# A change to a kernel

A Trainium2 kernel in raw Bass. Each change is traced through the code before it is run; then its result is given, and at the end why.

## The inputs

From the reference program:

~~~python
D_MODEL = 1024
BATCH = 1
SEQ = 1024
DEPTH = 1
MIX_WIDTH = D_MODEL // 2
HG_KEY_DIM = 128
HG_HEADS = MIX_WIDTH // HG_KEY_DIM
HG_VAL_DIM = MIX_WIDTH // HG_HEADS
HG_KEY_WIDTH = HG_HEADS * HG_KEY_DIM
HG_WIDTH = HG_HEADS * HG_VAL_DIM
HG_CHUNK = 64
DIFF_HEAD_DIM = 64
DIFF_HEADS = MIX_WIDTH // (2 * DIFF_HEAD_DIM)
DIFF_QK_WIDTH = DIFF_HEADS * 2 * DIFF_HEAD_DIM
DIFF_V_WIDTH = DIFF_HEADS * 2 * DIFF_HEAD_DIM
Q_BLOCK = 128
IN_WIDTH = 2 * HG_KEY_WIDTH + 2 * HG_WIDTH + 2 * DIFF_QK_WIDTH + 2 * DIFF_V_WIDTH + 2 * D_MODEL
RMS_EPS = 1e-6
kernel_name = "hybrid_hgrn2_diffattn_gated_block"
_drawn_inputs = setup_inputs
def setup_inputs(seed: int = 0) -> dict:
    key = jax.random.key(seed)
    ks = jax.random.split(key, 20)
    f32 = jnp.float32
    n = lambda k, shape, s: jax.random.normal(k, shape, f32) * s
    return {
        "x": n(ks[0], (BATCH, SEQ, D_MODEL), 1.0),
        "c": n(ks[1], (BATCH, D_MODEL), 1.0),
        "w_ada": n(ks[2], (DEPTH, D_MODEL, 3 * D_MODEL), D_MODEL ** -0.5),
        "b_ada": n(ks[3], (DEPTH, 3 * D_MODEL), 0.01),
        "g_pre": 1.0 + n(ks[4], (DEPTH, D_MODEL), 0.02),
        "g_post": 1.0 + n(ks[5], (DEPTH, D_MODEL), 0.02),
        "w_in": n(ks[6], (DEPTH, D_MODEL, IN_WIDTH), D_MODEL ** -0.5),
        "lb_logits": n(ks[7], (DEPTH + 1, HG_KEY_WIDTH), 0.5),
        "hg_norm_gain": 1.0 + n(ks[8], (DEPTH, HG_WIDTH), 0.02),
        "lambda_q1": n(ks[9], (DEPTH, DIFF_HEAD_DIM), 0.1),
        "lambda_k1": n(ks[10], (DEPTH, DIFF_HEAD_DIM), 0.1),
        "lambda_q2": n(ks[11], (DEPTH, DIFF_HEAD_DIM), 0.1),
        "lambda_k2": n(ks[12], (DEPTH, DIFF_HEAD_DIM), 0.1),
        "diff_norm_gain": 1.0 + n(ks[13], (DEPTH, DIFF_V_WIDTH), 0.02),
        "w_branch_a": n(ks[14], (DEPTH, HG_WIDTH, D_MODEL), HG_WIDTH ** -0.5),
        "w_branch_b": n(ks[15], (DEPTH, DIFF_V_WIDTH, D_MODEL), DIFF_V_WIDTH ** -0.5),
        "w_out": n(ks[16], (DEPTH, D_MODEL, D_MODEL), D_MODEL ** -0.5),
    }
def setup_inputs(seed=0):
    import zlib
    import numpy as np
    out = dict(_drawn_inputs(seed))
    spreads = {}
    factors = {'b_ada': 3.826,
     'g_pre': 3.243,
     'g_post': 13.595,
     'hg_norm_gain': 31.342,
     'lambda_q1': 27.691,
     'lambda_k1': 41.558,
     'lambda_k2': 37.352,
     'diff_norm_gain': 38.007,
     'lambda_q2': 8.0}
    for name, (base, spread) in spreads.items():
        noise = np.random.default_rng([zlib.crc32(name.encode()), seed]).standard_normal(out[name].shape)
        drawn = base * np.exp(spread * noise) if base else spread * noise
        out[name] = __import__('jax').numpy.asarray(drawn.astype(out[name].dtype))
    for name, factor in factors.items():
        out[name] = (out[name] * factor).astype(out[name].dtype)
    return out
~~~

## The kernel

This version passes the check below. Parts that the changes do not touch are left out, as marked.

~~~python
from contextlib import ExitStack
import numpy as np
import concourse.bass as bass
from concourse import mybir
ALU = mybir.AluOpType
ACT = mybir.ActivationFunctionType
AX_X = mybir.AxisListType.X
F32 = mybir.dt.float32
F32R = mybir.dt.float32r
I32 = mybir.dt.int32
P = 128
D = 1024
S = 1024
KT = D // P
NT = S // P
HALF = 512
HEADS = 4
MIX = 512
LEVELS = [1, 2, 4, 8, 16, 32, 64]
EPS = 1e-6
# ... lines 21 to 25 left out
RS = 2.0 ** -12
OVER = P / (RS * 2.0 ** 128)
RS_HALF = 2.0 ** -6
SCRATCH = 1024
BASE = {"q": 0, "f": 512, "i": 1024, "hg": 1536, "dq": 2048, "dk": 2560, "dv": 3072, "dg": 3584,
        "ma": 4096, "mb": 5120}
PAIRS = [("f", "q"), ("i", "hg"), ("dv", "dq"), ("dk", "dg")]
GROUPS = 4 * (HEADS + 2)
# ... lines 34 to 39 stand in the diff
def tile_of(g, j):
    r, pair = divmod(g, 4)
    if r < HEADS:
        return PAIRS[pair][j], r
    return ("ma" if r == HEADS else "mb"), 2 * pair + j
def at_product(r, kind_pair, x):
    return PROD * (4 * r + kind_pair) + x
def use(n):
    return n - 6
def slot(v):
    return v % 4 if v < 8 else (v - 8) % 3
def ring_at(v):
    return v - 3 if v < 11 else v - 2
def high_on_act(g):
    return g >= 2
def act_highs(v):
    return v - use(2 * PROD)
def pool_highs(v):
    return v
def act_reads(n):
    return sum((m % PROD) in COPIED for m in range(n + 1))
def dve_reads(n):
    return sum((m % PROD) in ADDED for m in range(2 * PROD, n + 1))
# ... lines 63 to 77 left out
CLIPA_AT, SQA_AT, OVERA_AT, ROOTA_AT, FINA_AT = (58, 59), (59, 60), (63, 70), (73, 73), (75, 76)
GATEA_AT, MULA_AT = (25, 28), (26, 29)
GATEA_0, MULA_0 = (30, 33), (31, 34)
# ... lines 81 to 87 stand in the diff
    for h in range(HEADS):
        s = m - ROUND_SLOTS * (h + 1)
        for name, at in (("dvt", DVT_AT), ("ssb", SSB_AT)):
            out += [(name, h, z) for z in range(2) if s == at[z]]
        for p, i in enumerate(ROWS):
# ... lines 93 to 96 left out
            out += [("tr", h, 2 * i + half) for half, at in enumerate(TR_AT[p]) if s == at]
    for h in range(HEADS):
# ... lines 99 to 116 left out
    return sum(x[0] in names for x in ORDER[:AT[u]])
def y_act(u):
    return before(u, [k for k, e in BANK_Y.items() if e == "act"])
def y_dve(u):
    return before(u, [k for k, e in BANK_Y.items() if e == "dve"])
# ... lines 122 to 129 left out
def build(nc, x, c, w_ada, b_ada, g_pre, g_post, w_in, lb_logits, hg_norm_gain, lambda_q1, lambda_k1,
          lambda_q2, lambda_k2, diff_norm_gain, w_branch_a, w_branch_b, w_out, out):
    ctx = ExitStack()
    with ctx:
        BLOCK = 4096
        START = SCRATCH + 128
        def block_at(name, at, n=1, dt=F32, shape=None):
            return nc.alloc_sbuf_tensor_at(name, shape or [P, int(n * 1024)], dt, offset=START + int(at * BLOCK))
        b_hi = [block_at(f"b_hi{m}", 4 * m, 2, F32R) for m in range(PROD)]
        b_lo = [block_at(f"b_lo{m}", 4 * m + 2, 2, F32R) for m in range(PROD)]
        b_raw = [block_at(f"b_raw{m}", 4 * m + 2, 2) for m in range(PROD)]
# ... lines 141 to 149 left out
        w_hi = [block_at(f"w_hi{n}", 32 + n, 0.5, F32R) for n in range(4)]
        w_lo = [block_at(f"w_lo{n}", 32.5 + n, 0.5, F32R) for n in range(4)]
        w_sum = [block_at(f"w_sum{n}", 32.5 + n, 0.5) for n in range(3)]
# ... lines 153 to 175 left out
        vec_rows = block_at("vec_rows", 52, 1, F32, [P, P])
        lam_in = block_at("lam_in", 52.5, 0.5, F32, [P, 4, 64])
        ada_g = [block_at(f"ada_g{n}", 47 + n) for n in range(4)]
# ... lines 179 to 202 stand in the diff
            small_at[0] += 4 * ((n + 7) // 8 * 8)
            return t
        ident = small("ident", P)
        causal = small("causal", P)
        ones = small("ones", P)
# ... lines 208 to 227 left out
        ss_o, r_o, t_o = col(NT), col(NT), col(1)
        assert used[0] <= 256
        o_dram = [nc.dram_tensor(f"o_kept{b}", [HEADS, P, S], F32).ap() for b in "ab"]
        pj = [ctx.enter_context(nc.psum_tensor(f"pj{n}", [P, HALF], F32)) for n in range(2)]
        sp = ctx.enter_context(nc.psum_tensor("sp", [P, 2, 1024], F32))
        bx = ctx.enter_context(nc.psum_tensor("bx", [P, HALF], F32))
        by = ctx.enter_context(nc.psum_tensor("by", [P, HALF], F32))
        def sem(name):
            return ctx.enter_context(nc.semaphore(name))
# ... lines 237 to 259 left out
        s_t1, s_t2, s_t3, s_t4 = sem("s_t1"), sem("s_t2"), sem("s_t3"), sem("s_t4")
        s_bhi = [sem(f"s_bhi{m}") for m in range(PROD)]
        s_blo = [sem(f"s_blo{m}") for m in range(PROD)]
        s_wq = [[sem(f"s_wq{z}_{m}") for m in range(4)] for z in range(2)]
        s_whi = sem("s_whi")
        s_whj = sem("s_whj")
        s_wsum = sem("s_wsum")
        s_wlo = sem("s_wlo")
        s_first = sem("s_first")
        s_proj = sem("s_proj")
        s_pja = sem("s_pja")
        s_pjd = sem("s_pjd")
# ... lines 272 to 276 left out
        s_unit = {n: sem("s_u_" + n) for n in ("ssa", "pv", "tr", "ssb", "vt", "lev", "kt", "dvt", "st", "o", "br", "qk")}
# ... lines 278 to 295 left out
        s_olo = [sem(f"s_olo{b}") for b in "ab"]
        s_wb = [sem(f"s_wb{z}") for z in range(2)]
        s_wbhi = sem("s_wbhi")
# ... lines 299 to 321 stand in the diff
        x_v = x[0]
        out_v = out[0]
        nc_ok = nc.allow_non_contiguous_dma(reason="columns of small vectors")
        ctx.enter_context(nc_ok)
        block = ctx.enter_context(nc.Block())
        mod_bank = sp[:, 1, HALF:2 * HALF]
        br_banks = [by, bx, sp[:, 1, 0:HALF], sp[:, 1, HALF:2 * HALF]]
        first_banks = [[by[:, :], bx[:, :]], [pj[0][:, :], pj[1][:, :]],
                       [sp[:, 0, 0:HALF], sp[:, 0, HALF:2 * HALF]], [sp[:, 1, 0:HALF], mod_bank]]
        XT_BANKS = [0, 1, 2, 3, 4, 5, 6, 0, 4, 5, 6, 4, 5, 6, 4, 5]
        xt_bank = [[first_banks[j][th] for th in range(2) for j in range(4)][n] for n in XT_BANKS]
        def part(t, n):
            return t[:, n * HALF:(n + 1) * HALF]
        def home(g, j, half):
            name, n = tile_of(g, j)
# ... lines 337 to 342 stand in the diff
                eng.wait_ge(s_unit["dvt"], 2 * HEADS)
            elif e == 5:
                eng.wait_ge(s_unit["ssa"], 2 * HEADS)
            elif e in (3, 7):
                eng.wait_ge(s_oah, 2 * HEADS)
        @block.sync
        def _(sp_):
            def load_w(g):
                for m in range(4):
                    j, kh = divmod(m, 2)
# ... lines 353 to 356 left out
            def load_wb(m):
# ... lines 358 to 360 left out
                src = (w_branch_a if b == 0 else w_branch_b)[0].rearrange("(k p) n -> p k n", p=P)
# ... lines 362 to 384 left out
            for g in range(2, GROUPS):
# ... lines 386 to 400 left out
                if pair == 1 and 2 <= r <= HEADS + 1:
                    sp_.wait_ge(s_obh, 2 * (r - 1))
                    sp_.dma_start(o_dram[1][r - 2], ob[:, :]).then_inc(s_kept[1], 16)
            for b in range(2):
                sp_.wait_ge(s_kept[b], 16 * HEADS)
            sp_.wait_ge(s_wlo, use(PROD * (GROUPS - 1)))
            load_wb(0)
            load_wb(1)
            sp_.wait_ge(s_proj, use(STEPS - PROD + M1) + 1)
            for h in range(HEADS):
                sp_.dma_start(o_raw[0][h][:, :], o_dram[0][h]).then_inc(s_or[0], 16)
# ... lines 412 to 439 stand in the diff
        N_CONST = 10 + 2 + 6 + 6
        @block.gpsimd
        def _(pool):
            def select(view, pattern, base, mult, fill, op=ALU.is_ge):
                pool.affine_select(out=view, in_=view, compare_op=op, fill=fill, base=base,
                                   pattern=pattern, channel_multiplier=mult).then_inc(s_const, 1)
                done[0] += 1
            done = [0]
            for t, v in [(ident, 0.0), (causal, 0.0), (ones, 1.0)] + [(m, 1.0) for m in masks] + [(sc, 0.0)]:
                pool.memset(t[:, :], v).then_inc(s_const, 1)
                done[0] += 1
# ... lines 451 to 458 left out
            sums = [0]
# ... lines 460 to 465 left out
            def ring_free(v):
                if v >= 4:
                    pool.wait_ge(s_proj, ring_at(v))
# ... lines 469 to 485 left out
            def weights(g, m):
# ... lines 487 to 496 left out
                elif m == M6:
                    s2 = w_sum[slot(v)]
# ... lines 499 to 512 left out
            for v in range(8):
                kh, j = divmod(v, 4)
                ring_free(v)
                pool.wait_ge(s_wq[j // 2][2 * (j % 2) + kh], 16)
                split(v, 0, w_raw[j // 2][2 * (j % 2) + kh])
            first_sum(2)
            for g in range(2, GROUPS):
                for m in range(PROD):
                    weights(g, m)
                if g + 1 < GROUPS:
                    first_sum(g + 1)
            def wb_low(m):
                z = m % 2
                if m < 2:
                    pool.wait_ge(s_kept[0], 16 * HEADS)
# ... lines 528 to 551 stand in the diff
                name, h, n = u
                if name in BANK_X:
                    if x_act(u):
# ... lines 555 to 560 left out
                if name == "qk":
# ... lines 562 to 567 left out
                    for c0 in range(0, w, HALF):
                        c1_ = min(c0 + HALF, w)
                        for m in range(2):
                            rows = slice(64 * m, 64 * m + 64)
                            last = pe.matmul(sp[:, m, c0:c1_], dq[rows, i * P:(i + 1) * P], dk[rows, c0:c1_],
# ... lines 573 to 576 left out
                if name == "tr":
                    i, half = divmod(n, 2)
                    pe.wait_ge(s_comb, row_no(h, i) + 1)
                    for kk in range(4 * half, min(i + 1, 4 * half + 4)):
                        last = pe.transpose(bx[:, (kk % 4) * P:(kk % 4 + 1) * P], p0[i % 2][:, kk * P:(kk + 1) * P],
                                            ident[:, :])
                elif name == "pv":
                    i = n
                    pe.wait_ge(s_xa, x_act(("tr", h, 2 * i + (i >= 4))) + 1)
                    for kk in range(i + 1):
                        last = pe.matmul(by[:, 0:P], va_tok[:, kk * P:(kk + 1) * P], at[:, kk * P:(kk + 1) * P],
# ... lines 588 to 699 left out
            for j in range(4):
                if j == 3:
                    pe.wait_ge(s_mod, len(PIECES))
                for kk in range(4):
                    if j == 0:
                        pe.wait_ge(s_bl, 4 + kk + 1)
                    last = first_product(j, 0, 1, kk)
                last.then_inc(s_proj, 1)
            for j, th in ((0, 0), (1, 0), (0, 1), (1, 1)):
                pe.wait_ge(s_wlo, 5 + j)
                for kk in range(4):
                    if j == 0:
                        pe.wait_ge(s_bl, 8 + 4 * th + kk + 1)
                    last = first_product(j, 1, th, kk)
                last.then_inc(s_proj if th else s_first, 1)
            for n in range(16):
# ... lines 716 to 721 left out
                last = first_product(j, 1, th, kk)
                if kk == 3:
                    last.then_inc(s_proj if th else s_first, 1)
            def product(n, half):
                g, m = divmod(n, PROD)
                v = use(n)
                if half == 0:
                    if n in (2 * PROD, 2 * PROD + 1):
                        pe.wait_ge(s_pja, 4)
                    elif (n - 2) % PROD in COPIED:
                        pe.wait_ge(s_pja, act_reads(n - 2))
                    else:
                        pe.wait_ge(s_pjd, dve_reads(n - 2))
# ... lines 735 to 740 stand in the diff
                    bank, wh, wl = pj[n % 2], w_hi[slot(v)][:, ks], w_lo[slot(v)][:, ks]
                    pe.matmul(bank[:, :], wh, part(b_hi[m], kk), start=(fresh and kk == 0), stop=False, skip_group_check=True)
                    pe.matmul(bank[:, :], wh, part(b_lo[m], kk), start=False, stop=False, skip_group_check=True)
                    last = pe.matmul(bank[:, :], wl, part(b_hi[m], kk), start=False, stop=(kk == 3), skip_group_check=True)
                if half == 1:
                    last.then_inc(s_proj, 1)
            for m in range(4 * PROD, SLOTS):
                if m == 53:
                    pe.wait_ge(s_agd, KT)
                    for e in range(KT):
                        last = pe.matmul(bx[:, e:e + 1], acc_g[:, e * P:(e + 1) * P], ones[:, 0:1], start=True, stop=True)
# ... lines 752 to 757 left out
            def branch(n):
                b, mh = divmod(n, 2 * KT)
                m, half = divmod(mh, 2)
                bank = br_banks[n % 4]
# ... lines 762 to 772 left out
                for h in range(HEADS):
                    pe.wait_ge(s_olo[b], h + 1)
                    hs = slice(h * P, (h + 1) * P)
                    os_ = slice(h * S + half * HALF, h * S + (half + 1) * HALF)
                    pe.matmul(bank[:, :], wb_hi[z][:, hs], o_hi[b][:, os_], start=(h == 0), stop=False)
                    pe.matmul(bank[:, :], wb_hi[z][:, hs], o_lo[b][:, os_], start=False, stop=False)
                    last = pe.matmul(bank[:, :], wb_lo[z][:, hs], o_hi[b][:, os_], start=False, stop=(h == HEADS - 1))
                last.then_inc(s_unit["br"], 1)
            for n in range(4 * KT):
                branch(n)
                if n == 16:
                    pe.wait_ge(s_pja, act_reads(STEPS - 1))
                    pe.wait_ge(s_pjd, dve_reads(STEPS - 1))
                    for e in range(KT):
# ... lines 787 to 818 stand in the diff
            for v in (c, b_ada, g_pre, g_post, hg_norm_gain, diff_norm_gain, lb_logits):
                rows = v.rearrange("a (k p) -> (a k) p", p=P)
                act.dma_start(vec_rows[row:row + rows.shape[0], :], rows).then_inc(s_small, 16)
                row += rows.shape[0]
            def square(t):
# ... lines 824 to 826 left out
                act.activation(sq_x[:, :], x_in[:, t * D:(t + 1) * D], ACT.Square,
                               accum_out=ss_x[:, t:t + 1]).then_inc(s_ssx, 1)
# ... lines 829 to 840 left out
            def affine(e):
                kh, th, kk = e // 8, e // 4 % 2, e % 4
# ... lines 843 to 846 left out
            def block_high(e):
                kh, th, kk = e // 8, e // 4 % 2, e % 4
# ... lines 849 to 898 left out
            def sum_high(m, raw):
                act.activation(b_hi[m][:, :], raw[:, :], ACT.Copy).then_inc(s_bhi[m], 1)
            def event(n):
                g, m = divmod(n, PROD)
                r = g // 4
                if m not in COPIED:
                    return
                act.wait_ge(s_proj, use(n) + 1)
                bank = pj[n % 2]
                if m == M1:
                    if g > 2:
                        act.wait_ge(s_pjd, dve_reads(n - PROD + M7 - M1))
                    act.activation(snap_a[:, :], bank[:, :], ACT.Copy).then_inc(s_pja, 1)
                elif m == M6:
                    if g > 2:
                        act.wait_ge(s_pjd, dve_reads(n - PROD + M3 - M6))
                    act.activation(snap_b[:, :], bank[:, :], ACT.Copy).then_inc(s_pja, 1)
# ... lines 916 to 921 stand in the diff
                    if name == "q":
                        act.wait_ge(s_unit["o"], 2 * r)
                    elif name == "hg" and r:
                        act.wait_ge(s_oah, 2 * r)
                    elif name == "dq" and r:
                        act.wait_ge(s_unit["qk"], 16 * r)
                    elif name == "dq":
                        act.wait_ge(s_bl, 16)
                    elif name == "dg" and r:
                        act.wait_ge(s_obh, 2 * r)
                    elif name == "dg":
                        act.wait_ge(s_t3, 1)
                    elif name == "ma":
                        y_free(act, e)
                    elif name == "mb":
                        act.wait_ge(s_obh, 2 * HEADS)
                    act.activation(dst, bank[:, :], ACT.Sigmoid if name == "mb" else ACT.Copy).then_inc(s_pja, 1)
# ... lines 939 to 944 left out
            def forget(r, half):
# ... lines 946 to 951 left out
                else:
                    bank = first_banks[0][half]
# ... lines 954 to 1053 left out
            for m in range(2 * PROD, SLOTS + 2):
# ... lines 1055 to 1106 left out
                if m in SUM_HIGH_AT:
# ... lines 1108 to 1112 left out
                    elif e == M7:
                        act.wait_ge(s_t3, 1)
                    else:
                        act.wait_ge(s_t4, 1)
                    sum_high(e, b_raw[e])
# ... lines 1118 to 1120 left out
                if m == 2 * (STEPS - PROD + M2 + 3):
                    o_high(0)
                if m == 2 * (STEPS - PROD + M7 + 2):
# ... lines 1124 to 1165 stand in the diff
            seq = [0]
            def then(ins):
                seq[0] += 1
                ins.then_inc(s_dv, 1)
                dve.wait_ge(s_dv, seq[0])
# ... lines 1171 to 1173 left out
            dve.tensor_tensor(lb_diff, lb_raw[:, 0:HEADS], lb_raw[:, HEADS:2 * HEADS], ALU.subtract).then_inc(s_lb, 1)
            dve.wait_ge(s_sigc, 1)
            then(dve.tensor_tensor(c_silu, c_col, c_sig, ALU.mult))
# ... lines 1177 to 1256 left out
            def sum_low(m, raw):
                dve.wait_ge(s_bhi[m], 1)
                dve.tensor_tensor(b_lo[m][:, :], raw[:, :], b_hi[m][:, :].bitcast(F32), ALU.subtract).then_inc(s_blo[m], 1)
# ... lines 1260 to 1262 left out
            def event(n):
                g, m = divmod(n, PROD)
                r = g // 4
                if m not in ADDED:
# ... lines 1267 to 1272 stand in the diff
                elif name == "q":
                    dve.wait_ge(s_unit["o"], 2 * r)
                elif name == "i" and r:
                    dve.wait_ge(s_unit["dvt"], 2 * r)
                elif name == "i":
                    dve.wait_ge(s_blo[M6], 1)
                elif name == "dv":
                    dve.wait_ge(s_unit["vt"], 2 * (r + 1))
                elif name == "dq" and r:
                    dve.wait_ge(s_unit["qk"], 16 * (r - 1) + 8)
                elif name == "dk" and r:
                    dve.wait_ge(s_unit["qk"], 16 * r)
                elif name in ("dq", "dk"):
                    dve.wait_ge(s_bl, 16)
                elif name == "hg" and r:
                    dve.wait_ge(s_oah, 2 * r)
                elif name == "dg" and r:
                    dve.wait_ge(s_obh, 2 * (r - 1) + 1)
                elif name == "dg":
                    dve.wait_ge(s_t3, 1)
                elif name == "ma":
                    y_free(dve, e)
                elif name == "mb":
                    dve.wait_ge(s_obh, 2 * HEADS)
                dve.wait_ge(s_proj, use(n) + 1)
                dve.wait_ge(s_pja, act_reads({M2: n - 1, M7: n - 1, M3: n - 3}[m]))
                dve.tensor_tensor(home(g, j, half), pj[n % 2][:, :], snap[:, :], ALU.add).then_inc(s_pjd, 1)
# ... lines 1300 to 1313 left out
            def unit(u):
# ... lines 1315 to 1323 left out
                elif name == "lev":
                    dve.wait_ge(s_unit["lev"], 8 * h + n + 1)
                    if n == 0:
                        if h:
                            dve.wait_ge(s_unit["o"], 2 * h)
                        for z in range(2):
# ... lines 1330 to 1333 left out
                            ins = dve.tensor_tensor(dst, src, eye.to_broadcast([64, NT, 64]), ALU.mult)
# ... lines 1335 to 1356 left out
                elif name == "st":
# ... lines 1358 to 1362 left out
                    for cc in range(4 * n, min(4 * n + 4, NT - 1)):
# ... lines 1364 to 1366 left out
                        else:
                            ins = dve.scalar_tensor_tensor(out=dst, in0=st[:, (cc - 1) * P:cc * P], scalar=f128_[:, cc:cc + 1],
# ... lines 1369 to 1404 left out
            for m in range(2 * PROD, SLOTS + 2):
# ... lines 1406 to 1451 left out
                if m == 61:
                    dve.wait_ge(s_lame, 1)
                    then(dve.tensor_tensor(neg_lam, lam_exp[:, 1:2], lam_exp[:, 0:1], ALU.subtract))
                    then(dve.tensor_scalar(neg_lam, neg_lam, -LAM_INIT, None, ALU.add))
                if m == 54:
                    dve.wait_ge(s_gps, 1)
                    then(dve.tensor_tensor(gate_col, bx[:, 0:KT], b_gate, ALU.add))
                    dve.tensor_tensor(gate_col, gate_col, post_col, ALU.mult).then_inc(s_gp, 1)
# ... lines 1460 to 1469 stand in the diff
                if n == 0:
                    dve.wait_ge(s_ms, 25)
                elif n == 2 * KT:
                    dve.wait_ge(s_ms, 28)
                    dve.wait_ge(s_pja, act_reads(STEPS - 1))
                dve.wait_ge(s_unit["br"], n + 1)
                bank = br_banks[n % 4]
                if b == 0:
                    dve.tensor_tensor(part(y[m], half), bank[:, :], part(y[m], half), ALU.mult).then_inc(s_bro, 1)
# ... lines 1479 to 1517 stand in the diff
    import concourse.bacc as bacc
    from concourse.bass_utils import run_bass_kernel_spmd
    nc = bacc.Bacc("TRN2", target_bir_lowering=False, num_devices=1, dynamic_dma_scratch_size=SCRATCH)
    arrays, args = {}, []
    for name in _INS:
        a = np.ascontiguousarray(inputs[name])
        arrays[f"in_{name}"] = a
        args.append(nc.dram_tensor(f"in_{name}", a.shape, mybir.dt.from_np(a.dtype), kind="ExternalInput").ap())
    out = nc.dram_tensor("out_x", inputs["x"].shape, F32, kind="ExternalOutput").ap()
# ... lines 1527 to 1529 left out
~~~

## The check

Each version is built for the chip and then run in the instruction-level simulator with its race detector on. The run must end, and the outputs must be finite and agree with the reference within bounds. A version can fail by a data race, a semaphore race, a deadlock, NaN or inf, wrong values, a read of memory that it has not written, or a refusal by the build. The simulator fills memory that was never written with NaN and refuses most reads of bytes that still belong to an earlier tile.

## Change 1, to the kernel above

~~~diff
--- before.py
+++ after.py
@@ -34,6 +34,8 @@
 PROD = 7
 STEPS = GROUPS * PROD
 ROUND = 4 * PROD
+PAIRS_OUT = NT // 2
+END = STEPS + PAIRS_OUT * PROD
 M1, M2, M6, M5, M7, M3, M4 = range(PROD)
 COPIED = (M1, M6, M5, M4)
 ADDED = (M2, M7, M3)
@@ -81,7 +83,6 @@
 SUM_HIGH_AT = {16: M6, 20: M5, 24: M7, 28: M4}
 SUM_LOW_AT = {17: M6, 21: M5, 26: M7, 30: M4}
 EVICT_AT = {19: (2, 0), 23: (2, 1), 27: (3, 0), 29: (3, 1)}
-Y_LOW_POOL = [0, 2, 4]
 PIECES = [(0, 2), (2, 4), (4, 8)]
 def units(m):
     out = []
@@ -179,24 +180,20 @@
         acc_g = block_at("acc_g", 53)
         Y_AT = [36, 38, 40, 41, 43, 37, 39, 42]
         y = [block_at(f"y{m}", Y_AT[m]) for m in range(KT)]
-        y_lo = [block_at(f"y_lo{m}", Y_AT[m], 1, F32R) for m in range(KT)]
         sb = [block_at(f"sb{m}", 44 + m) for m in range(KT)]
-        y_hi = [block_at(f"y_hi{m}", 44 + m, 1, F32R) for m in range(KT)]
+        y_all = block_at("y_all", 44, 8)
         o_raw = [[block_at(f"o_raw{b}{h}", (0, 12)[b] + h) for h in range(HEADS)] for b in range(2)]
         o_hi = [block_at(f"o_hi{b}", (4, 16)[b], 4, F32R) for b in range(2)]
         o_lo = [block_at(f"o_lo{b}", (8, 20)[b], 4, F32R) for b in range(2)]
         wb_raw = [block_at(f"wb_raw{z}", 28 + z / 2, 0.5) for z in range(2)]
         wb_hi = [block_at(f"wb_hi{z}", 29 + z / 2, 0.5, F32R) for z in range(2)]
         wb_lo = [block_at(f"wb_lo{z}", 52 + z / 2, 0.5, F32R) for z in range(2)]
-        WO_RAW = [24, 25, 26, 27, 12, 13, 14, 15]
-        WO_HI = [0, 1, 2, 3, 4, 5, 6, 7]
-        wo_raw = [block_at(f"wo_raw{m}", WO_RAW[m]) for m in range(KT)]
-        wo_lo = [block_at(f"wo_lo{m}", WO_RAW[m], 1, F32R) for m in range(KT)]
-        wo_hi = [block_at(f"wo_hi{m}", WO_HI[m], 1, F32R) for m in range(KT)]
-        gp_row = block_at("gp_row", 8)
-        res = [block_at(f"res{n}", 9 + n) for n in range(2)]
-        sq_o = block_at("sq_o", 11)
-        y2n = [block_at(f"y2n{n}", 20 + n) for n in range(2)]
+        wo_12 = block_at("wo_12", 24, 2)
+        wo_22 = block_at("wo_22", 30, 2)
+        gp_row = block_at("gp_row", 53)
+        sq_o = block_at("sq_o", 28)
+        rows_o = [[block_at(f"rows_o{z}{j}", 36 + 2 * z + j) for j in range(2)] for z in range(2)]
+        res = [block_at(f"res{n}", 40 + n) for n in range(4)]
         small_at = [START + 54 * BLOCK + 2048]
         def small(name, n, dt=F32):
             t = nc.alloc_sbuf_tensor_at(name, [P, n], dt, offset=small_at[0])
@@ -299,23 +296,18 @@
         s_wblo = sem("s_wblo")
         s_bro = sem("s_bro")
         s_ysum = sem("s_ysum")
-        s_wo = [sem(f"s_wo{n}") for n in range(KT)]
-        s_wohi = sem("s_wohi")
-        s_wolo = sem("s_wolo")
-        s_yhi = sem("s_yhi")
-        s_ylo, s_ylop = sem("s_ylo"), sem("s_ylop")
+        s_wo = [sem(f"s_wo{n}") for n in range(4)]
         s_agl = [sem(f"s_agl{n}") for n in range(4)]
         s_agd = sem("s_agd")
         s_gpr = sem("s_gpr")
         s_gps = sem("s_gps")
         s_gp = sem("s_gp")
         s_gb = sem("s_gb")
-        s_y2 = sem("s_y2")
         s_y2s = sem("s_y2s")
         s_ro = sem("s_ro")
         s_rsqo = sem("s_rsqo")
         s_y2f = sem("s_y2f")
-        s_xr = [sem(f"s_xr{n}") for n in range(2)]
+        s_xr = [sem(f"s_xr{n}") for n in range(4)]
         s_fin, s_finp = sem("s_fin"), sem("s_finp")
         s_out = [sem(f"s_out{n}") for n in range(2)]
         w_in_v = w_in[0].rearrange("(k p) n -> p k n", p=P)
@@ -337,6 +329,11 @@
             buf = {"f": f, "q": q, "i": stage, "hg": gate_a, "dq": dq, "dk": dk, "dv": stage, "dg": gate_b,
                    "ma": y[n % KT], "mb": sb[n % KT]}[name]
             return part(buf, half)
+        def y_tile(j, kh, t):
+            v = y_all[:, :].rearrange("p (k n) -> p k n", k=KT)
+            return v[:, 4 * kh:4 * kh + 4, (t + 4 * j) * P:(t + 4 * j + 1) * P]
+        def in_four(t):
+            return t.rearrange("p (k n) -> p k n", k=4)
         def y_free(eng, e):
             eng.wait_ge(s_unit["o"], 2 * HEADS)
             if e == 4:
@@ -412,28 +409,37 @@
             sp_.wait_ge(s_proj, use(STEPS - PROD + M5) + 1)
             for h in range(HEADS):
                 sp_.dma_start(o_raw[1][h][:, :], o_dram[1][h]).then_inc(s_or[1], 16)
+            def load_wo(n, dst, kh, nh):
+                src = w_out[0, kh * HALF:(kh + 1) * HALF, nh * HALF:(nh + 1) * HALF].rearrange("(k p) n -> p k n", p=P)
+                sp_.dma_start(in_four(dst[:, :]), src).then_inc(s_wo[n], 16)
+            def load_res(i):
+                t, j = divmod(i, 2)
+                sp_.dma_start(res[i % 4][:, :], x_v[(t + 4 * j) * P:(t + 4 * j + 1) * P, :]).then_inc(s_xr[i % 4], 16)
+            sp_.wait_ge(s_olo[0], HEADS)
+            load_wo(0, b_raw[M1], 0, 0)
             sp_.wait_ge(s_proj, use(STEPS - 1) + 1)
-            for kk in range(4):
-                sp_.dma_start(wo_raw[kk][:, :], w_out[0, kk * P:(kk + 1) * P, :]).then_inc(s_wo[kk], 16)
+            load_wo(1, wo_12, 0, 1)
+            sp_.wait_ge(s_wlo, use(STEPS - 1) + 1)
+            load_wo(2, wo_22, 1, 1)
             for m in range(2, 2 * KT):
                 load_wb(m)
-                if m == 4:
-                    sp_.wait_ge(s_olo[1], HEADS)
-                if 4 <= m < 8:
-                    sp_.dma_start(wo_raw[m][:, :], w_out[0, m * P:(m + 1) * P, :]).then_inc(s_wo[m], 16)
-            for t in range(NT):
-                if t == 0:
+                if m == 10:
                     sp_.wait_ge(s_unit["br"], 16)
-                if t >= 2:
-                    sp_.wait_ge(s_fin, t - 1)
-                sp_.dma_start(res[t % 2][:, :], x_v[t * P:(t + 1) * P, :]).then_inc(s_xr[t % 2], 16)
-                if t >= 1:
-                    sp_.wait_ge(s_fin, t)
-                    sp_.dma_start(out_v[(t - 1) * P:t * P, :], y2n[(t - 1) % 2][:, :]).then_inc(s_out[(t - 1) % 2], 16)
+                    load_wo(3, b_raw[M2], 1, 0)
+            sp_.wait_ge(s_ysum, 2 * KT)
+            for i in range(4):
+                load_res(i)
+            for i in range(NT - 1):
+                t, j = divmod(i, 2)
+                sp_.wait_ge(s_fin, i + 1)
+                sp_.dma_start(out_v[(t + 4 * j) * P:(t + 4 * j + 1) * P, :], rows_o[t % 2][j][:, :]).then_inc(s_out[t % 2], 16)
+                if i + 4 < NT:
+                    load_res(i + 4)
+            last = rows_o[1][1]
             sp_.wait_ge(s_fin, NT)
-            sp_.dma_start(out_v[(NT - 1) * P:NT * P, HALF:D], part(y2n[1], 1)).then_inc(s_out[1], 16)
+            sp_.dma_start(out_v[(NT - 1) * P:NT * P, HALF:D], part(last, 1)).then_inc(s_out[1], 16)
             sp_.wait_ge(s_finp, 1)
-            sp_.dma_start(out_v[(NT - 1) * P:NT * P, 0:HALF], part(y2n[1], 0)).then_inc(s_out[1], 16)
+            sp_.dma_start(out_v[(NT - 1) * P:NT * P, 0:HALF], part(last, 0)).then_inc(s_out[1], 16)
             sp_.wait_ge(s_out[0], 16 * NT // 2)
             sp_.wait_ge(s_out[1], 16 * NT // 2 + 16)
         N_IDENT = 10 + 1
@@ -528,24 +534,46 @@
                 pool.wait_ge(s_wbhi, m + 1)
                 pool.tensor_tensor(wb_lo[z][:, :], wb_raw[z][:, :], wb_hi[z][:, :].bitcast(F32),
                                    ALU.subtract).then_inc(s_wblo, 1)
-            def wo_low(kk):
-                pool.wait_ge(s_wohi, kk + 1)
-                pool.tensor_tensor(wo_lo[kk][:, :], wo_raw[kk][:, :], wo_hi[kk][:, :].bitcast(F32),
-                                   ALU.subtract).then_inc(s_wolo, 1)
-            def y_low(m):
-                pool.wait_ge(s_yhi, m + 1)
-                pool.tensor_tensor(y_lo[m][:, :], y[m][:, :], y_hi[m][:, :].bitcast(F32), ALU.subtract).then_inc(s_ylop, 1)
             for m in range(2 * KT):
                 wb_low(m)
-                if m - 10 in Y_LOW_POOL:
-                    y_low(m - 10)
-                if 3 <= m < 7:
-                    wo_low(m - 3)
-                if 10 <= m < 14:
-                    wo_low(m - 6)
+            def combine_y(dst, a, b, op):
+                pool.wait_ge(s_wsum, sums[0])
+                pool.tensor_tensor(dst, a, b, op).then_inc(s_wsum, 1)
+                sums[0] += 1
+                pool.wait_ge(s_wsum, sums[0])
+            def low_y(v, raw):
+                ring_free(v)
+                pool.wait_ge(s_whj, act_highs(v) + 1)
+                pool.tensor_tensor(in_four(w_lo[slot(v)][:, :]), raw, in_four(w_hi[slot(v)][:, :].bitcast(F32)),
+                                   ALU.subtract).then_inc(s_wlo, 1)
+            def first_sum_y(t):
+                pool.wait_ge(s_ysum, KT)
+                combine_y(y_tile(1, 0, t), y_tile(0, 0, t), y_tile(1, 0, t), ALU.subtract)
+            first_sum_y(0)
+            for t in range(PAIRS_OUT):
+                a11, a12, a21, a22 = [y_tile(j, kh, t) for j in range(2) for kh in range(2)]
+                v = use(STEPS + PROD * t)
+                low_y(v + M1, a11)
+                low_y(v + M2, a12)
+                s2 = in_four(w_sum[slot(v + M6)][:, :])
+                ring_free(v + M6)
+                pool.wait_ge(s_ysum, 2 * KT)
+                pool.wait_ge(s_wlo, v + M6)
+                combine_y(s2, a22, a21, ALU.subtract)
+                combine_y(a11, s2, a11, ALU.add)
+                low_y(v + M6, s2)
+                combine_y(a12, a12, a22, ALU.subtract)
+                low_y(v + M5, a11)
+                low_y(v + M7, a21)
+                combine_y(a12, a12, a21, ALU.add)
+                low_y(v + M3, a12)
+                low_y(v + M4, a22)
+                if t + 1 < PAIRS_OUT:
+                    first_sum_y(t + 1)
             pool.wait_ge(s_y2f, NT)
-            pool.wait_ge(s_xr[1], 16 * NT // 2)
-            pool.tensor_tensor(part(y2n[1], 0), part(y2n[1], 0), part(res[1], 0), ALU.add).then_inc(s_finp, 1)
+            pool.wait_ge(s_xr[3], 32)
+            last = rows_o[1][1]
+            pool.tensor_tensor(part(last, 0), part(last, 0), part(res[3], 0), ALU.add).then_inc(s_finp, 1)
         @block.tensor
         def _(pe):
             def unit(u):
@@ -735,6 +763,9 @@
                     pe.wait_ge(s_wlo, v + 1)
                     if g == 2 and m in (M6, M5, M7, M4):
                         pe.wait_ge(s_blo[m], 1)
+                    if g == GROUPS:
+                        pe.wait_ge(s_gpr, 1)
+                        pe.wait_ge(s_blo[m], 2 if m in (M6, M5, M7, M4) else 1)
                 fresh = m in (M1, M2, M5)
                 for kk in (2 * half, 2 * half + 1):
                     ks = slice(kk * P, (kk + 1) * P)
@@ -787,32 +818,9 @@
                         last = pe.matmul(pj[e // 4][:, (e % 4) * P:(e % 4 + 1) * P], gate_col[:, e:e + 1].to_broadcast([P, P]),
                                          ident[:, :], start=True, stop=True)
                     last.then_inc(s_gb, 1)
-            for t in range(NT - 1):
-                if t >= 2:
-                    pe.wait_ge(s_y2f, t - 1)
-                for kk in range(KT):
-                    if t == 0:
-                        if kk in Y_LOW_POOL:
-                            pe.wait_ge(s_ylop, Y_LOW_POOL.index(kk) + 1)
-                        else:
-                            pe.wait_ge(s_ylo, kk + 1 - sum(e < kk for e in Y_LOW_POOL))
-                        pe.wait_ge(s_wolo, kk + 1)
-                    yh, yl = (b[kk][:, t * P:(t + 1) * P] for b in (y_hi, y_lo))
-                    for lhs, rhs in ((yh, wo_hi), (yh, wo_lo), (yl, wo_hi)):
-                        for n in range(2):
-                            last = pe.matmul(sp[:, t % 2, n * HALF:(n + 1) * HALF], lhs, part(rhs[kk], n),
-                                             start=(kk == 0 and lhs is yh and rhs is wo_hi),
-                                             stop=(kk == KT - 1 and lhs is yl))
-                last.then_inc(s_y2, 1)
-            for n in range(2):
-                pe.wait_ge(s_y2f, NT - 2)
-                for kk in range(KT):
-                    yh, yl = (b[kk][:, (NT - 1) * P:NT * P] for b in (y_hi, y_lo))
-                    for lhs, rhs in ((yh, wo_hi), (yh, wo_lo), (yl, wo_hi)):
-                        last = pe.matmul(sp[:, 1, n * HALF:(n + 1) * HALF], lhs, part(rhs[kk], n),
-                                         start=(kk == 0 and lhs is yh and rhs is wo_hi),
-                                         stop=(kk == KT - 1 and lhs is yl))
-                last.then_inc(s_y2, 1)
+            for n in range(STEPS, END):
+                for half in range(2):
+                    product(n, half)
         @block.scalar
         def _(act):
             row = 0
@@ -916,6 +924,12 @@
                 elif m == M5:
                     act.wait_ge(s_pjd, dve_reads(n + M2 - M5))
                     act.activation(snap_a[:, :], bank[:, :], ACT.Copy).then_inc(s_pja, 1)
+                elif g >= GROUPS:
+                    t = g - GROUPS
+                    act.wait_ge(s_ysum, 2 * KT)
+                    if t >= 2:
+                        act.wait_ge(s_out[t % 2], 32 * (t // 2))
+                    act.activation(part(rows_o[t % 2][1], 0), bank[:, :], ACT.Copy).then_inc(s_pja, 1)
                 else:
                     name, e = tile_of(g, 1)
                     dst = home(g, 1, 0)
@@ -1124,42 +1138,75 @@
                     o_high(1)
                 if m in (SLOTS - 10, SLOTS - 8):
                     wb_high((m - SLOTS + 10) // 2)
-            def wo_high(kk):
-                act.wait_ge(s_wo[kk], 16)
-                if kk == 4:
-                    act.wait_ge(s_unit["br"], 16)
-                act.activation(wo_hi[kk][:, :], wo_raw[kk][:, :], ACT.Copy).then_inc(s_wohi, 1)
+            def y_high(n):
+                g, m = divmod(n, PROD)
+                t = g - GROUPS
+                v = use(n)
+                a11, a12, a21, a22 = [y_tile(j, kh, t) for j in range(2) for kh in range(2)]
+                act.wait_ge(s_proj, ring_at(v))
+                if m in (M1, M2, M4):
+                    act.wait_ge(s_ysum, {M1: KT - 1, M2: 2 * KT - 1, M4: 2 * KT}[m])
+                else:
+                    act.wait_ge(s_wsum, 5 * (g - 2) + {M6: 2, M5: 3, M7: 1, M3: 5}[m])
+                raw = {M1: a11, M2: a12, M6: in_four(w_sum[slot(v)][:, :]), M5: a11, M7: a21, M3: a12, M4: a22}[m]
+                act.activation(in_four(w_hi[slot(v)][:, :]), raw, ACT.Copy).then_inc(s_whj, 1)
             for n in range(4 * KT):
                 if n % 2 == 0 and 2 <= n < 4 * KT - 2:
                     wb_high(n // 2 + 1)
-                if n in (2, 4, 6, 8):
-                    if n == 2:
-                        act.wait_ge(s_olo[0], HEADS)
-                    wo_high(n // 2 - 1)
-                if n in (18, 20, 22, 24):
-                    wo_high(4 + (n - 18) // 2)
+                if n == 6:
+                    act.wait_ge(s_olo[0], HEADS)
+                    act.wait_ge(s_wo[0], 16)
+                    sum_high(M1, b_raw[M1])
+                if n == 10:
+                    act.wait_ge(s_olo[1], HEADS)
+                    act.wait_ge(s_t1, 5)
+                    sum_high(M5, b_raw[M5])
                 if n == 18:
+                    act.wait_ge(s_t2, 5)
+                    act.wait_ge(s_unit["br"], 16)
+                    sum_high(M6, b_raw[M4])
                     act.wait_ge(s_gb, 1)
                     act.activation(gp_row[:, 0:HALF], pj[0][:, :], ACT.Copy)
                     act.activation(gp_row[:, HALF:D], pj[1][:, :], ACT.Copy).then_inc(s_gpr, 1)
-                if n >= 16 and n % 2 == 1:
-                    m = (n - 16) // 2
-                    act.wait_ge(s_ysum, 2 * (m + 1))
-                    act.activation(y_hi[m][:, :], y[m][:, :], ACT.Copy).then_inc(s_yhi, 1)
-            def root_o(t):
-                act.wait_ge(s_ro, t + 1)
-                act.activation(r_o[:, t:t + 1], r_o[:, t:t + 1], ACT.Sqrt, scale=RS_HALF * RS_HALF).then_inc(s_rsqo, 1)
-            for t in range(NT - 1):
-                act.wait_ge(s_y2, t + 1)
-                if t:
-                    act.wait_ge(s_y2s, t)
-                act.activation(sq_o[:, :], sp[:, t % 2, :], ACT.Square, accum_out=ss_o[:, t:t + 1]).then_inc(s_y2s, 1)
-                root_o(t)
-            for n in range(2):
-                act.wait_ge(s_y2, NT + n)
-                act.wait_ge(s_y2s, NT - 1 + n)
-                act.activation(sq_o[:, 0:HALF], sp[:, 1, n * HALF:(n + 1) * HALF], ACT.Square,
-                               accum_out=(ss_o[:, NT - 1:NT], t_o)[n]).then_inc(s_y2s, 1)
+                if n == 20:
+                    act.wait_ge(s_wo[3], 16)
+                    sum_high(M2, b_raw[M2])
+                if n == 28:
+                    y_high(STEPS + M1)
+            def square_o(i, src, dst):
+                if i:
+                    act.wait_ge(s_y2s, i)
+                act.activation(sq_o[:, 0:src.shape[-1]], src, ACT.Square, accum_out=dst).then_inc(s_y2s, 1)
+            def root_o(i):
+                act.wait_ge(s_ro, i + 1)
+                act.activation(r_o[:, i:i + 1], r_o[:, i:i + 1], ACT.Sqrt, scale=RS_HALF * RS_HALF).then_inc(s_rsqo, 1)
+            y_high(STEPS + M2)
+            act.wait_ge(s_unit["br"], 4 * KT)
+            sum_high(M3, wo_22)
+            for n in range(STEPS, END):
+                t, x = divmod(n - STEPS, PROD)
+                if n > STEPS:
+                    event(n - 1)
+                if n + 2 < END:
+                    y_high(n + 2)
+                if t == 0 and x == 1:
+                    act.wait_ge(s_t3, 2)
+                    sum_high(M7, b_raw[M7])
+                if t == 0 and x == 2:
+                    sum_high(M4, b_raw[M4])
+                if t and x == 0:
+                    i = 2 * t - 1
+                    act.wait_ge(s_pja, act_reads(n - 1))
+                    square_o(i, rows_o[(t - 1) % 2][1][:, :], ss_o[:, i:i + 1])
+                    root_o(i)
+                if x == PROD - 1:
+                    i = 2 * t
+                    act.wait_ge(s_pjd, dve_reads(n - 1))
+                    square_o(i, rows_o[t % 2][0][:, :], ss_o[:, i:i + 1])
+                    root_o(i)
+            square_o(NT - 1, part(rows_o[1][1], 1), ss_o[:, NT - 1:NT])
+            act.wait_ge(s_proj, use(END - 1) + 1)
+            square_o(NT, pj[(END - 1) % 2][:, :], t_o)
             root_o(NT - 1)
         @block.vector
         def _(dve):
@@ -1267,6 +1314,15 @@
                     return
                 j, half = {M2: (0, 0), M7: (1, 1), M3: (0, 1)}[m]
                 snap = snap_b if m == M3 else snap_a
+                if g >= GROUPS:
+                    t = g - GROUPS
+                    dve.wait_ge(s_ysum, 2 * KT)
+                    if t >= 2:
+                        dve.wait_ge(s_out[t % 2], 32 * (t // 2))
+                    dve.wait_ge(s_proj, use(n) + 1)
+                    dve.wait_ge(s_pja, act_reads({M2: n - 1, M7: n - 1, M3: n - 3}[m]))
+                    dve.tensor_tensor(part(rows_o[t % 2][j], half), pj[n % 2][:, :], snap[:, :], ALU.add).then_inc(s_pjd, 1)
+                    return
                 name, e = tile_of(g, j)
                 if name == "f":
                     dve.wait_ge(s_unit["st"], 2 * r)
@@ -1460,10 +1516,11 @@
                 if m == 2 * (STEPS - PROD + M6 + 3):
                     o_low(0)
             o_low(1)
-            def y_low(m):
-                dve.wait_ge(s_yhi, m + 1)
-                dve.tensor_tensor(y_lo[m][:, :], y[m][:, :], y_hi[m][:, :].bitcast(F32),
-                                  ALU.subtract).then_inc(s_ylo, 1)
+            def combine_w(m, a, b, done):
+                dve.tensor_tensor(b_raw[m][:, :], a[:, :], b[:, :], ALU.subtract).then_inc(done, 1)
+            def low_w(m, raw, done):
+                dve.wait_ge(s_bhi[m], done)
+                dve.tensor_tensor(b_lo[m][:, :], raw[:, :], b_hi[m][:, :].bitcast(F32), ALU.subtract).then_inc(s_blo[m], 1)
             for n in range(4 * KT):
                 b, mh = divmod(n, 2 * KT)
                 m, half = divmod(mh, 2)
@@ -1479,39 +1536,74 @@
                 else:
                     dve.tensor_tensor(part(sb[m], half), bank[:, :], part(sb[m], half), ALU.mult).then_inc(s_bro, 1)
                     dve.wait_ge(s_bro, n + 1)
-                    dve.tensor_tensor(part(y[m], half), part(y[m], half), part(sb[m], half), ALU.add).then_inc(s_ysum, 1)
-                    if half == 0 and m and m - 1 not in Y_LOW_POOL:
-                        y_low(m - 1)
-            y_low(KT - 1)
-            def norm_o(t):
-                if t == NT - 1:
+                    dve.tensor_tensor(part(sb[m], half), part(y[m], half), part(sb[m], half), ALU.add).then_inc(s_ysum, 1)
+                if n == 6:
+                    dve.wait_ge(s_olo[1], HEADS)
+                    dve.wait_ge(s_wo[0], 16)
+                    dve.wait_ge(s_wo[1], 16)
+                    combine_w(M5, wo_12, b_raw[M1], s_t1)
+                if n == 8:
+                    dve.wait_ge(s_t1, 5)
+                    dve.wait_ge(s_wo[2], 16)
+                    dve.wait_ge(s_proj, use(STEPS - 1) + 1)
+                    combine_w(M4, wo_22, b_raw[M5], s_t2)
+                if n == 10:
+                    dve.wait_ge(s_t2, 5)
+                    low_w(M1, b_raw[M1], 1)
+                if n == 12:
+                    low_w(M5, b_raw[M5], 2)
+                if n == 18:
+                    low_w(M6, b_raw[M4], 2)
+                if n == 20:
+                    dve.wait_ge(s_wo[3], 16)
+                    dve.wait_ge(s_blo[M6], 2)
+                    combine_w(M4, b_raw[M2], b_raw[M4], s_t4)
+                if n == 22:
+                    dve.wait_ge(s_t4, 2)
+                    low_w(M2, b_raw[M2], 1)
+            def norm_o(i):
+                t, j = divmod(i, 2)
+                if i == NT - 1:
                     dve.wait_ge(s_y2s, NT + 1)
-                    then(dve.tensor_tensor(ss_o[:, t:t + 1], ss_o[:, t:t + 1], t_o, ALU.add))
+                    then(dve.tensor_tensor(ss_o[:, i:i + 1], ss_o[:, i:i + 1], t_o, ALU.add))
                 else:
-                    dve.wait_ge(s_y2s, t + 1)
-                then(dve.tensor_scalar(ss_o[:, t:t + 1], ss_o[:, t:t + 1], RS / D, EPS * RS, ALU.mult, ALU.add))
-                dve.reciprocal(r_o[:, t:t + 1], ss_o[:, t:t + 1]).then_inc(s_ro, 1)
-                dve.wait_ge(s_rsqo, t + 1)
-            for t in range(NT - 1):
-                norm_o(t)
-                if t == 0:
+                    dve.wait_ge(s_y2s, i + 1)
+                then(dve.tensor_scalar(ss_o[:, i:i + 1], ss_o[:, i:i + 1], RS / D, EPS * RS, ALU.mult, ALU.add))
+                dve.reciprocal(r_o[:, i:i + 1], ss_o[:, i:i + 1]).then_inc(s_ro, 1)
+                dve.wait_ge(s_rsqo, i + 1)
+                if i == 0:
                     dve.wait_ge(s_gpr, 1)
-                if t >= 2:
-                    dve.wait_ge(s_out[t % 2], 16 * (t // 2))
-                dve.scalar_tensor_tensor(out=y2n[t % 2][:, :], in0=sp[:, t % 2, :], scalar=r_o[:, t:t + 1], in1=gp_row[:, :],
+            def finish_o(i):
+                t, j = divmod(i, 2)
+                o = rows_o[t % 2][j][:, :]
+                norm_o(i)
+                dve.scalar_tensor_tensor(out=o, in0=o, scalar=r_o[:, i:i + 1], in1=gp_row[:, :],
                                          op0=ALU.mult, op1=ALU.mult).then_inc(s_y2f, 1)
-                dve.wait_ge(s_y2f, t + 1)
-                dve.wait_ge(s_xr[t % 2], 16 * (t // 2 + 1))
-                dve.tensor_tensor(y2n[t % 2][:, :], y2n[t % 2][:, :], res[t % 2][:, :], ALU.add).then_inc(s_fin, 1)
+                dve.wait_ge(s_y2f, i + 1)
+                dve.wait_ge(s_xr[i % 4], 16 * (i // 4 + 1))
+                dve.tensor_tensor(o, o, res[i % 4][:, :], ALU.add).then_inc(s_fin, 1)
+            dve.wait_ge(s_unit["br"], 4 * KT)
+            combine_w(M7, wo_22, wo_12, s_t3)
+            low_w(M3, wo_22, 1)
+            for n in range(STEPS + 1, END):
+                t, x = divmod(n - STEPS, PROD)
+                event(n - 1)
+                if t == 0 and x == 2:
+                    dve.wait_ge(s_t3, 2)
+                    low_w(M7, b_raw[M7], 2)
+                    low_w(M4, b_raw[M4], 2)
+                if t and x == 0:
+                    finish_o(2 * t - 1)
+                if x == PROD - 1:
+                    finish_o(2 * t)
             norm_o(NT - 1)
-            dve.wait_ge(s_out[1], 16 * (NT // 2 - 1))
-            for n in range(2):
-                dve.scalar_tensor_tensor(out=part(y2n[1], n), in0=sp[:, 1, n * HALF:(n + 1) * HALF],
-                                         scalar=r_o[:, NT - 1:NT], in1=part(gp_row, n), op0=ALU.mult,
-                                         op1=ALU.mult).then_inc(s_y2f, 1)
+            last = rows_o[1][1]
+            for n, src in enumerate((pj[(END - 1) % 2][:, :], part(last, 1))):
+                dve.scalar_tensor_tensor(out=part(last, n), in0=src, scalar=r_o[:, NT - 1:NT], in1=part(gp_row, n),
+                                         op0=ALU.mult, op1=ALU.mult).then_inc(s_y2f, 1)
             dve.wait_ge(s_y2f, NT + 1)
-            dve.wait_ge(s_xr[1], 16 * NT // 2)
-            dve.tensor_tensor(part(y2n[1], 1), part(y2n[1], 1), part(res[1], 1), ALU.add).then_inc(s_fin, 1)
+            dve.wait_ge(s_xr[3], 32)
+            dve.tensor_tensor(part(last, 1), part(last, 1), part(res[3], 1), ALU.add).then_inc(s_fin, 1)
 _INS = ["x", "c", "w_ada", "b_ada", "g_pre", "g_post", "w_in", "lb_logits", "hg_norm_gain", "lambda_q1", "lambda_k1",
         "lambda_q2", "lambda_k2", "diff_norm_gain", "w_branch_a", "w_branch_b", "w_out"]
 def kernel(**inputs):
~~~

### Trace

1. Hunks in order.
   - Constants: `PAIRS_OUT = 4`, `END = STEPS + 28`; `Y_LOW_POOL` goes.
   - Layout: `y_hi`/`y_lo` go. `y_all` comes at block 44, 8 long. `wo_12` sits at 24, `wo_22` at 30, `gp_row` at 53, `sq_o` at 28, `rows_o` at 36–39, `res` at 40–43.
   - Semaphores: six dropped, `s_wo` 8 to 4, `s_xr` 2 to 4.
   - Helpers `y_tile`, `in_four`.
   - Sync queue: four w_out quadrant loads, residual loads, stores by row pair.
   - Pool: `low_y`, `combine_y`.
   - PE: `product(n, half)` for 28 more steps on `pj`.
   - ACT: `y_high`, `sum_high` on w_out parts, `square_o`.
   - DVE: `event` for g >= GROUPS, `combine_w`, `low_w`, the add feeding `s_ysum`, `finish_o`.

2. Weight-side algebra. `b_raw[M1]` gets B11, `wo_12` B12, `wo_22` B22, `b_raw[M2]` B21. `combine_w(M5, wo_12, b_raw[M1], s_t1)` gives T1 = B12−B11. `combine_w(M4, wo_22, b_raw[M5], s_t2)` gives T2 = B22−T1, and `sum_high(M6, b_raw[M4])` takes its high part into M6. Then `combine_w(M4, b_raw[M2], b_raw[M4], s_t4)` gives B21−T2, and M7 gets B22−B12. This is a consistent seven-product scheme.

3. Activation-side algebra. `first_sum_y` stores a11−a21 in a21. Then s2 = a22−a11+a21, a11 becomes a21+a22, and a12 becomes a12−a22+a11−a21 = a12−s2. Each operand pairs with its weight from step 2. For t=0 the index `(t + 4 * j) * P` is 0 or 512; for t=3 it is 384 or 896. The output rows use the same index, so the shapes agree.

4. Do the new w_out buffers land on live bytes? With M1,M2,M6,M5,M7,M3,M4 = 0..6, `b_raw[M1]` is 2–4 (old `o_raw[0]`), loaded after `sp_.wait_ge(s_olo[0], HEADS)`. `b_hi[M5]`/`b_raw[M5]` at 12–16 lie on `o_raw[1]`; both writers wait `s_olo[1]`. `b_hi[M6]` at 8–10 lies on `o_lo[0]`; ACT waits `s_unit["br"]` 16. `b_raw[M2]` at 6–8 lies on `o_hi[0]`; sync waits 16 too. M7 and M3 at 16–24 lie on `o_hi[1]`/`o_lo[1]`; DVE and ACT wait br 32. All close.

5. Is `b_raw[M4]` overwritten before M6 is finished with it? DVE at n=20 waits `s_blo[M6]` 2, and `low_w(M6, ...)` itself waits `s_bhi[M6]` 2, so both readers are done. `sum_high(M4)` overwrites `wo_12` at 24–26; its last reader is `combine_w(M7, ...)`. ACT waits `s_t3` 2 at x == 1, before M4 at x == 2, and DVE had waited `s_t4` 2 before that combine. Closed.

6. `s_wsum` counts. `y_high` expects 5*(g−2) plus M7:1, M6:2, M5:3, M3:5. For g=24 the base is 110; pool's combines go 111 (a21), 112 (s2), 113 (a11), 114 and 115 (a12). For t=1, `first_sum_y(1)` gives 116 = 115+1. Each combine drains before the next. The in-place overwrites of a11 and a12 follow `pool.wait_ge(s_wlo, v + M6)`, hence both low parts, and each low part waited for ACT's high part through `s_whj`. Closed, taking the base of 110 from weights code that is partly left out.

7. Ring and deadlock. `ring_at(x)` = x−2 is the count reached once product x−3 is done, the previous user of a three-slot ring. ACT, at step x=1, waits for pool's third sum (M5), which needs `s_whj` for M1 and M2 only. PE's first product waits `s_gpr`, given at ACT's n=18, and `s_blo[M1]` 1, at DVE n=10. At x == 2 DVE waits `s_bhi[M7]` and `s_bhi[M4]`, which ACT issues at x=1 and x=2 without waiting for that DVE step. No cycle appears.

8. Output rows. For j=0 the halves come from M2 (x=1) and M3 (x=5), and the row is finished at x=6. For j=1 they come from M7 and M4, finished at the next x=0. ACT waits `s_pjd` at x=6 and `s_pja` at x=0 before the squares. Reuse at t=2 waits `s_out[0]` 32, both stores of t=0. Last row: `s_y2f` reaches 7 after i=6, 8 after the `pj` half, 9 after the other; pool waits NT=8. `s_xr[3]` ends at 32. Closed.

9. Who writes `y_all`? It spans 44–52. `sb[m]` is at 44+m, so `y_all` is exactly the eight `sb` tiles, k = m. `y[m]` is at `Y_AT[m]`, 36–43, and no byte is shared. For b = 0 the DVE writes `part(y[m], half)`; for b = 1 it writes `part(sb[m], half)` = bank times gate.

10. Which of these holds the branch sum? The new line is `dve.tensor_tensor(part(y[m], half), part(y[m], half), part(sb[m], half), ALU.add).then_inc(s_ysum, 1)`. Its destination is `y[m]`, in 36–43. First trip n=16: m=0, half 0, the sum lands in block 36, while block 44 keeps the branch-b product alone. Middle trip n=23: m=3, half 1, block 41. Last trip n=31: block 42. No printed line copies 36–43 to 44–52.

11. Does a later reader use `y`? `y_high`, `low_y` and `combine_y` all read through `y_tile`, which views `y_all`. The old reads of `y[m]` (`y_hi`, `y_lo`) are removed. `rows_o` at 36–39 and `res` at 40–43 overwrite the sums after `s_ysum` 16. So the sums are discarded and products M1..M4 run on branch b alone.

12. Does step 10 also make a race or an unwritten read? `s_ysum` follows `dve.wait_ge(s_bro, n + 1)`, so the `sb` writes complete before the add and its signal; the add's `sb` read is covered by the same signal. The bytes of `y_all` are written and finite. M1's wait 7 covers m=0..3 at half 0, and M2's wait 15 covers m=4..7. The row and residual writes wait for all 16. So the order is right and only the contents are wrong.

13. Size of the error. The whole branch-a term is missing before w_out. The root mean square normalisation that follows rescales the row but cannot restore its direction. `g_post` is multiplied by 13.595 and the result is gated and added to x, so the difference is of the order of the added term itself, far above rounding.

14. Weighing. Steps 4–8 close the ordering of the printed accesses, and nothing shows a hang, a NaN or a build refusal. Step 10 holds on every schedule: the sum goes to `y[m]` and the output product reads `sb`. The forecast is a finished run with finite outputs that disagree with the reference.

Verdict before the run: it gives wrong values (chance of passing: 4 in 100).

### Result

The version read memory that it had not written, or went out of bounds.

~~~text
RuntimeError: Attempt to read data for sbuf tensor y_all_167 (id: 124) accessed memory that's potentially conflicting with
  - sb0_159 (line 138, 
~~~

## Trying a fix

The message refuses a read through `y_all` of bytes that belong to `sb0`; it is cut inside the `sb0_159` entry. `y_all` and the eight `sb` tiles are separate allocations over blocks 44 to 52. The branch products are written as `part(sb[m], half)`, and `y_tile`, which the change added, reads them as `y_all`, through which no printed line writes. The line that the diff removes has `y[m]` as the sum's destination, and step 10 took it for the new line; the tool finds it 0 times in the failing version, and the diff's new line has `sb[m]`, the place that the product reads. With either one, `sb0` is the last owner of block 44. The repair has to write the sum under `y_all`. Changing the sum's destination reaches all sixteen halves; no other printed tile is read under a name that never wrote it.

~~~diff
--- before.py
+++ after.py
@@ -1537,5 +1537,5 @@
                     dve.tensor_tensor(part(sb[m], half), bank[:, :], part(sb[m], half), ALU.mult).then_inc(s_bro, 1)
                     dve.wait_ge(s_bro, n + 1)
-                    dve.tensor_tensor(part(sb[m], half), part(y[m], half), part(sb[m], half), ALU.add).then_inc(s_ysum, 1)
+                    dve.tensor_tensor(part(y_all, 2 * m + half), part(y[m], half), part(sb[m], half), ALU.add).then_inc(s_ysum, 1)
                 if n == 6:
                     dve.wait_ge(s_olo[1], HEADS)
~~~

`part(y_all, 2 * m + half)` starts at column 1024 m + 512 half, exactly the bytes of `part(sb[m], half)`. The sixteen sums fill all 8192 columns under the tensor that `y_tile` views, and the `s_ysum` counts stay. The add is in place over its second input, element for element. While half 0 belongs to `y_all`, half 1 is still read as `sb[m]`, which needs ownership kept by bytes. A later fault, hidden so far, is the larger risk. Chance of passing: 77 in 100.

The patched version passed the check.

The run confirms that writing the sum through `y_all` meets the check, and that ownership goes by bytes, since half 1 is still read as `sb[m]`. The search line applied, which shows the destination was `sb[m]`. The addresses and values stay the same, so the patch quiets the check; it was not run on a chip. "through which no printed line writes" is false: Pool's `combine_y` writes through `y_tile`, after reading there. "The repair has to write the sum under `y_all`" is too strong: making the `sb` tiles views of `y_all` would also give the bytes one owner.

## Why change 1 failed

The rule that decides the case comes from the check and the message: most reads are refused while their bytes belong to another tensor, this one among them. `block_at` makes a separate allocation at each call, so two names over blocks 44 to 51 have two owners.

Before the change, `act.activation(y_hi[m][:, :], y[m][:, :], ACT.Copy)` wrote those blocks under `y_hi[m]`, the name TensorE then read.

For this overlap only the checker objects: the addresses are identical, and the `s_ysum` waits order the DVE stores before the reads. On a chip this is not run.

The trace in hindsight. Step 12 went wrong. It closed the question with "The bytes of `y_all` are written and finite", though step 9 had noted that `y_all` is exactly the eight `sb` tiles. It took written bytes as enough and never asked under which name. The two `block_at` lines, and the absence of any write through `y_all` before `y_tile(0, 0, t)` is first read, would have shown the refusal.

Steps 10, 11 and 13, with the "only the contents are wrong" of step 12 and the wrong values forecast in step 14, made the destination of the `s_ysum` add decide. They follow the line that the diff removes, with `y[m]`, but the new line, which the applied patch replaced in the failing version, has `part(sb[m], half)` as its destination. So the sum did reach the bytes that the output product reads, and the finding of a lost branch does not hold for the version that was run. It would not explain the result either, since a refused read stops the run before outputs are compared.

Step 14's "nothing shows a hang, a NaN or a build refusal" left out the refused read, so its forecast of a finished run was false.

To carry over. When a change reads bytes through an allocation that overlaps another, check that those bytes were last written under that allocation or a view of it. Matching addresses and correct semaphore order do not satisfy a checker that tracks which allocation owns the bytes.
